# A change to a kernel

A Trainium2 kernel in raw Bass. Each change is traced through the code before it is run; then its result is given, and at the end why.

## The inputs

From the reference program:

~~~python
D_MODEL = 1024
BATCH = 1
SEQ = 512
DEPTH = 2
GRID_W = 64
Q_BLOCK = 128
ROPE_THETA = 10000.0
EPS = 1e-6
GQA_HEADS = 8
GQA_KV_HEADS = 2
GQA_GROUP = GQA_HEADS // GQA_KV_HEADS
GQA_HEAD_DIM = 64
GQA_WIDTH = GQA_HEADS * GQA_HEAD_DIM
GQA_KV_WIDTH = GQA_KV_HEADS * GQA_HEAD_DIM
MLA_HEADS = 8
MLA_Q_RANK = 256
MLA_KV_RANK = 128
MLA_NOPE_DIM = 64
MLA_ROPE_DIM = 32
MLA_V_DIM = 64
MLA_QK_DIM = MLA_NOPE_DIM + MLA_ROPE_DIM
MLA_WIDTH = MLA_HEADS * MLA_V_DIM
MIX_WIDTH = GQA_WIDTH + MLA_WIDTH
IN_SIZES = (GQA_WIDTH, GQA_KV_WIDTH, GQA_KV_WIDTH, MLA_Q_RANK, MLA_KV_RANK + MLA_ROPE_DIM)
IN_WIDTH = sum(IN_SIZES)
IN_OFFSETS = tuple(int(v) for v in np.cumsum(IN_SIZES)[:-1])
MEM_TOKENS = 256
MEM_HEADS = 4
MEM_HEAD_DIM = 128
MEM_WIDTH = MEM_HEADS * MEM_HEAD_DIM
N_EXPERTS = 16
EXPERT_FF = 512
EC_CAPACITY_FACTOR = 2
CHUNK = 64
D_MIX = D_MODEL
A_WIDTH = D_MIX // 4
A_HEADS = 4
A_HEAD_DIM = A_WIDTH // A_HEADS
A_BLOCK = 128
POOL_WINDOWS = (2, 4, 8, 16)
def setup_inputs(seed=0):
    out = dict(first_inputs(seed))
    for name, value in second_inputs(seed + 1).items():
        if name != "x":
            out[name + "_2"] = value
    return out
def setup_inputs(seed=0):
    import zlib
    import numpy as np
    out = dict(_drawn_inputs(seed))
    spreads = {}
    factors = {'ln_mem': 7.04, 'ln_mem_kv': 4.555, 'a_vnorm_g_2': 4.468, 'conv_b_2': 2.714}
    for name, (base, spread) in spreads.items():
        noise = np.random.default_rng([zlib.crc32(name.encode()), seed]).standard_normal(out[name].shape)
        drawn = base * np.exp(spread * noise) if base else spread * noise
        out[name] = __import__('jax').numpy.asarray(drawn.astype(out[name].dtype))
    for name, factor in factors.items():
        out[name] = (out[name] * factor).astype(out[name].dtype)
    return out
~~~

## The kernel

This version passes the check below. Parts that the changes do not touch are left out, as marked.

~~~python
from contextlib import ExitStack
import concourse.bass as bass
from concourse import mybir
F32 = mybir.dt.float32
F32R = mybir.dt.float32r
ALU = mybir.AluOpType
ACT = mybir.ActivationFunctionType
AX = mybir.AxisListType
EPS = 1e-6
KB = 1024
NT = 4
D = 1024
NSTAGE = 6
NW = 3
LAG = 5
V1 = dict(ln_mix=(0, 8), ln_mem=(8, 8), ln_mem_kv=(16, 8), ln_ffn=(24, 8), qn=(32, 1), kn=(33, 1),
          mla_q=(34, 2), mla_kv=(36, 1), on=(37, 8))
NV1 = 45
V2 = dict(norm1=(0, 8), a_vnorm=(8, 2), b_scale=(10, 2), c_norm=(12, 4), norm2=(16, 8),
          conv_w=(24, 132), conv_b=(156, 44))
NV2 = 200
NV = 2 * (NV1 + NV2)
# ... lines 23 to 25 left out
    def __init__(self, eng):
        self.eng, self.used, self.val = eng, False, None
class DTok:
    def __init__(self, sem, val):
        self.sem, self.val = sem, val
class Prog:
    NAMES = ("pe", "act", "dve", "pool", "sp")
    def __init__(self, nc, ctx):
        self.nc, self.ctx = nc, ctx
        self.q = {e: [] for e in self.NAMES}
        self.sems = {e: ctx.enter_context(nc.semaphore(f"s_{e}")) for e in self.NAMES if e != "sp"}
        self.dsems, self.dcount = {}, {}
    def op(self, eng, fn, *waits):
        t = Tok(eng)
        if eng == "pool" and fn is not None:
            waits = waits + tuple(self.last("pool"))
        self.q[eng].append((fn, self.flat(waits), t))
        return t
    def flat(self, waits):
        out = []
        for w in waits:
            if w is None:
                continue
            if isinstance(w, (list, tuple)):
                out += self.flat(w)
            else:
                if isinstance(w, Tok):
                    w.used = True
                out.append(w)
        return out
    def dma(self, eng, sem, fn, *waits):
        if sem not in self.dsems:
            self.dsems[sem] = self.ctx.enter_context(self.nc.semaphore(f"d_{sem}"))
            self.dcount[sem] = 0
        self.dcount[sem] += 16
        t = DTok(sem, self.dcount[sem])
        self.q[eng].append((fn, self.flat(waits), t))
        return t
    def last(self, *engs):
        out = []
        for e in engs:
            for fn, _, t in reversed(self.q[e]):
                if fn is not None and isinstance(t, Tok):
                    out.append(t)
                    break
        return out
    def emit(self, block):
# ... lines 73 to 78 left out
        for e, deco in (("pe", block.tensor), ("act", block.scalar), ("dve", block.vector),
                        ("pool", block.gpsimd), ("sp", block.sync)):
            def body(eng, e=e):
                seen = {}
                for fn, waits, t in self.q[e]:
# ... lines 84 to 87 left out
                    for k, v in need.items():
                        if seen.get(k, 0) < v:
                            eng.wait_ge(self.dsems[k[2:]] if k.startswith("d_") else self.sems[k], v)
                            seen[k] = v
                    if fn is None:
# ... lines 93 to 100 left out
    def __init__(self, ap):
        self.ap, self.held, self.free = ap, False, []
def build(nc, x_in, mem_in, wpk, wg, wu, wd, vecs_in, c0_in, rope1_in, rope2_in, dtab_in, pool_in, sgu_in,
          fing_in, out):
    ctx = ExitStack()
    with ctx:
        P = Prog(nc, ctx)
        B0 = 16512
        names = [0]
        def at(name, off, shape, dt=F32):
            names[0] += 1
            return nc.alloc_sbuf_tensor_at(f"{name}_{names[0]}", shape, dt, offset=B0 + off)
        OX, OH, OA, OST, OWH, OWL, OT, OC = (k * KB for k in (0, 16, 48, 136, 160, 172, 184, 196))
        banks = [Bank(ctx.enter_context(nc.psum_tensor(f"ps{i}", [128, 512], F32))) for i in range(8)]
        turn = [0]
        def bank():
            for _ in range(8):
                b = banks[turn[0] % 8]
                turn[0] += 1
                if not b.held:
                    b.held = True
                    return b
            raise RuntimeError("no bank")
        def release(b, *toks):
            b.held, b.free = False, list(toks)
# ... lines 126 to 130 left out
        cosg = at("cosg", OC + 1408, [128, 512])
# ... lines 132 to 140 left out
        RT = c0[:, C_RT:C_RT + 128]
# ... lines 142 to 144 left out
        mhalf = c0[:, C_MH:C_MH + 16]
        def pe_mm(o, l, r, start, stop, *w, skip=False):
            return P.op("pe", lambda e: e.matmul(o, l, r, start=start, stop=stop, skip_group_check=skip), *w)
        def pe_tr(o, i, *w, n=128):
            return P.op("pe", lambda e: e.transpose(o, i, ident[0:n, 0:n]), *w)
        def act(o, i, f=ACT.Copy, *w, **kw):
            return P.op("act", lambda e: e.activation(o, i, f, **kw), *w)
        def tt(o, a, b, op, *w, eng="dve"):
            return P.op(eng, lambda e: e.tensor_tensor(o, a, b, op), *w)
        def ts(o, a, s1, op0, *w, s2=None, op1=None, eng="dve"):
            if op1 is None:
                return P.op(eng, lambda e: e.tensor_scalar(o, a, s1, None, op0), *w)
            return P.op(eng, lambda e: e.tensor_scalar(o, a, s1, s2, op0, op1), *w)
        def stt(o, a, s, b, op0, op1, *w, eng="dve"):
            return P.op(eng, lambda e: e.scalar_tensor_tensor(out=o, in0=a, scalar=s, in1=b, op0=op0, op1=op1), *w)
        def cp(o, i, *w, eng="dve"):
            return P.op(eng, lambda e: e.tensor_copy(o, i), *w)
        def f(ap):
            return ap.bitcast(F32)
# ... lines 164 to 166 left out
        NCH = wpk.shape[0]
        cs = dict(cur=0, loaded=0, split=0, limit=NCH, wfree=None)
        ch_dma, ch_split, ch_rel = {}, {}, {}
        def ch_load(*w):
            i = cs["loaded"]
            if i >= min(NCH, cs["limit"]):
                return
            cs["loaded"] += 1
            s = stage[i % NSTAGE]
            ch_dma[i] = P.dma("sp", f"st{i % NSTAGE}", lambda e: e.dma_start(s[:, :], wpk[i]),
                              ch_split.get(i - NSTAGE), *w)
        def ch_do_split():
            i = cs["split"]
            if i >= min(NCH, cs["limit"]) or (i >= NW and i - NW not in ch_rel):
                return False
            while cs["loaded"] <= i:
                ch_load()
            cs["split"] += 1
            s, h, lo = stage[i % NSTAGE], whi[i % NW], wlo[i % NW]
            rel = ch_rel.get(i - NW)
            a = act(h[:, :], s[:, :], ACT.Copy, ch_dma[i], rel, cs["wfree"])
            b = tt(lo[:, :], s[:, :], f(h[:, :]), ALU.subtract, a, ch_dma[i], rel, cs["wfree"])
            ch_split[i] = [a, b]
            ch_load()
            return True
        def chunk():
            i = cs["cur"]
            cs["cur"] += 1
            while cs["split"] <= i + 2:
                if not ch_do_split():
                    break
            assert cs["split"] > i
            return i, whi[i % NW], wlo[i % NW], ch_split[i]
        def ch_done(i, tok):
            ch_rel[i] = tok
# ... lines 202 to 215 left out
        def tm(acts, atoks, ntile, emit_out, before={}):
            K = len(acts)
            bs = [bank() for _ in range(ntile)]
            for c in range(K // 2):
                if c in before:
                    before[c]()
                i, wh, wl, tk = chunk()
                for m in range(ntile):
                    if (c, m) in before:
                        before[c, m]()
                    for kk in range(2):
                        k = 2 * c + kk
                        h, lo = wh[:, kk * 512:(kk + 1) * 512], wl[:, kk * 512:(kk + 1) * 512]
                        a, al = (y[:, m * 128:(m + 1) * 128] for y in acts[k])
                        for n, (l, r) in enumerate(((a, h), (a, lo), (al, h))):
                            t = pe_mm(bs[m].ap[:, :], l, r, k == 0 and n == 0, k == K - 1 and n == 2, tk,
                                      bs[m].free if k == 0 else None, atoks[k])
                    if c == K // 2 - 1:
                        emit_out(m, bs[m], t)
                ch_done(i, t)
        def parts(hi, lo, n):
            return [(hi[:, k, :], lo[:, k, :]) for k in range(n)]
        def rsqrt(col, n, *w):
            a = ts(st[:, col:col + n], st[:, col:col + n], EPS, ALU.add, *w, eng="pool")
            return tt(st[:, col:col + n], st[:, col:col + n], mhalf[:, 0:n] if n <= 16 else None, ALU.pow, a, eng="pool")
        xt = [[], [], [], []]
        sst = [[], [], [], []]
        stfree = {}
        def squares(m, h, junk, *w):
            return act(junk, x[:, m, h * 512:(h + 1) * 512], ACT.Square, *w, scale=1.0 / 32.0,
                       accum_out=st[:, 4 * h + m:4 * h + m + 1])
        def row_scale(m):
            o = st[:, 8 + m:9 + m]
            a = ts(o, st[:, m:m + 1], EPS, ALU.add, sst[m], s2=st[:, 4 + m:5 + m], op1=ALU.add, eng="pool")
            return tt(o, o, mhalf[:, 0:1], ALU.pow, a, eng="pool")
        def norm_row(m, free):
            r = row_scale(m)
            return ts(xn[:, m, :], x[:, m, :], st[:, 8 + m:9 + m], ALU.mult, r, xt[m], free)
        def to_features(src, stoks, ntile, gcol, hi, lo, dfree):
            toks = []
            N = ntile * 128
# ... lines 257 to 268 left out
        def two(src, hi, lo, stok, dfree, eng="dve"):
            a = act(hi, src, ACT.Copy, stok, dfree)
            d = tt(lo, src, f(hi), ALU.subtract, a, stok, dfree, eng=eng)
            return [a, d]
        def stat(tiles, toks, rhs, col, n, *w):
            b = bank()
            for m in range(NT):
                for i, s in enumerate(tiles):
                    t = pe_mm(b.ap[:, m * n:(m + 1) * n], s[:, m * 128:(m + 1) * 128], rhs, i == 0,
                              i == len(tiles) - 1, toks[i], b.free)
            return b, t
        def spread(col, n, ind, then):
            def rows():
# ... lines 282 to 284 left out
                def turned():
                    b = bank()
                    for m in range(NT):
                        t = pe_mm(b.ap[:, m * 128:(m + 1) * 128], rb[:, m * 128:(m + 1) * 128], ident, True, True, d,
                                  b.free if m == 0 else None)
                    rbs.append((rb, t))
                    stfree[col] = t
                    then(b, t)
# ... lines 293 to 295 left out
        def barrier():
            return P.last("pe", "act", "dve", "pool")
        def add_to_x(m, h, b, t):
            o = x[:, m, h * 512:(h + 1) * 512]
            d = tt(o, o, b.ap[:, :], ALU.add, t, xt[m])
            a = squares(m, h, b.ap[:, :], d)
            release(b, a)
            return d, a
        def residual(h, ahead=True):
            def go(m, b, t):
                if h == 0:
                    newx[m], news[m] = [], []
                d, a = add_to_x(m, h, b, t)
                newx[m].append(d)
                news[m].append(a)
                if h == 1:
                    xt[m], sst[m] = newx[m], news[m]
                    if ahead:
                        norm_ahead(m)
            return go
        newx, news = {}, {}
        xnt = {}
        def norm_ahead(m):
            if m == 0:
                xnt["free"] = barrier()
            else:
                xnt[m - 1] = norm_row(m - 1, xnt["free"])
            if m == NT - 1:
                xnt[m] = norm_row(m, xnt["free"])
        later = []
        def tick():
            cur = later[:]
            del later[:]
            for fn in cur:
                fn()
        def flush():
            while later:
                tick()
        for m in range(NT):
            xt[m] = [P.dma("sp", f"x{m}", lambda e, m=m: e.dma_start(x[:, m, :], x_in[m * 128:(m + 1) * 128, :]))]
        cd = [P.dma("act", "c0", lambda e: e.dma_start(c0[:, :], c0_in)),
              P.dma("act", "vec", lambda e: e.dma_start(vecs[:, :], vecs_in))]
        for j in range(NSTAGE):
            ch_load()
        rope_d = [P.dma("sp", "rope", lambda e, i=i, t=t: e.dma_start(t[:, :], rope1_in[i]))
                  for i, t in enumerate((cosg, sing, mcs))]
        for m in range(NT):
            sst[m] = [squares(m, h, xn[:, m, h * 512:(h + 1) * 512], xt[m]) for h in range(2)]
            xnt[m] = None
        for e in ("pe", "act", "dve", "pool"):
            P.op(e, None, cd)
        for m in range(NT):
            xnt[m] = norm_row(m, sst[m])
        for _ in range(2):
            ch_do_split()
        def attention(pairs, nk, Pr, PT, done, ptfree):
            KT = nk // 128
            U = [(p, h, qt) for p in range(len(pairs)) for h in range(len(pairs[p])) for qt in range(NT)]
            per = len(pairs[0]) * NT
            s1, s2 = {}, {}
            prfree = {}
            nP, nPT = len(Pr), len(PT)
            def S(u):
                p, h, qt = U[u]
                terms, v, tok, vtok, scale = pairs[p][h]
                b = bank()
                for n, (q, k) in enumerate(terms):
                    t = pe_mm(b.ap[:, 0:nk], q[:, qt * 128:(qt + 1) * 128], k, n == 0, n == len(terms) - 1, tok, b.free)
                c = 64 + 4 * (u % 8)
                rc = total(u - 2)
                mx = P.op("dve", lambda e: e.tensor_reduce(st[:, c:c + 1], b.ap[:, 0:nk], AX.X, ALU.max), t,
                          s2.get(u - 8))
                shares(u - 2, rc)
                ng = ts(st[:, c + 1:c + 2], st[:, c:c + 1], -scale, ALU.mult, mx)
                pr = Pr[u % nP]
                ex = act(pr, b.ap[:, 0:nk], ACT.Exp, ng, t, prfree.get(u - nP), bias=st[:, c + 1:c + 2], scale=scale,
                         accum_out=st[:, c + 2:c + 3])
                release(b, ex, mx)
                s1[u] = ex
            def total(u):
                c = 64 + 4 * (u % 8)
                return u in s1 and P.op("dve", lambda e: e.reciprocal(st[:, c + 3:c + 4], st[:, c + 2:c + 3]), s1[u])
            def shares(u, rc):
                c = 64 + 4 * (u % 8)
                if u in s1:
                    s2[u] = ts(Pr[u % nP], Pr[u % nP], st[:, c + 3:c + 4], ALU.mult, rc, s1[u])
            pt_tok = {}
            def T(u):
                p, h, qt = U[u]
                g = u // NT
                b = bank()
                pr = Pr[u % nP]
                for kt in range(KT):
                    t = pe_tr(b.ap[:, kt * 128:(kt + 1) * 128], pr[:, kt * 128:(kt + 1) * 128], s2[u],
                              b.free if kt == 0 else None)
                prfree[u] = t
                o = PT[g % nPT][:, :, qt * 128:(qt + 1) * 128]
                i = b.ap[:, 0:nk].rearrange("p (k q) -> p k q", k=KT)
                e = act(o, i, ACT.Copy, t, ptfree.get(g - nPT))
                release(b, e)
                pt_tok.setdefault(g, []).append(e)
            def PV(p):
                b = bank()
                hs = pairs[p]
                for kt in range(KT):
                    for h in range(len(hs)):
                        g = p * len(hs) + h
                        v, vtok = hs[h][1](kt), hs[h][3]
                        o = b.ap[64 * h:64 * h + 64, :] if len(hs) == 2 else b.ap[:, :]
                        t = pe_mm(o, v, PT[g % nPT][:, kt, :], kt == 0, kt == KT - 1, pt_tok[g], vtok, b.free)
                for h in range(len(hs)):
                    ptfree[p * len(hs) + h] = t
                done(p, b, t)
            for i in range(len(U) + LAG):
                if i < len(U):
                    S(i)
                elif i - 2 < len(U):
                    shares(i - 2, total(i - 2))
                tick()
                if i - LAG >= 0 and (i - LAG) % per == per - 1 and (i - LAG) // per < len(pairs):
                    PV((i - LAG) // per)
                if 0 <= i - 3 < len(U):
                    T(i - 3)
        def mixer(l, bar):
            vo = l * NV1
            A = lambda name, off, shape, dt=F32: at(name, OA + off, shape, dt)
            qs = [A(f"qs{i}", (16 + 2 * i if i < 4 else 2 * i) * KB, [128, 512], F32R) for i in range(8)]
            kh = [A(f"kh{i}", (4, 24)[i] * KB, [128, 512], F32R) for i in range(2)]
            kl = [A(f"kl{i}", (6, 26)[i] * KB, [128, 512], F32R) for i in range(2)]
            vg = A("vg", 28 * KB, [128, 4, 128])
            ckh = A("ckh", 30 * KB, [128, 1, 512], F32R)
            ckl = A("ckl", 32 * KB, [128, 1, 512], F32R)
            krope = A("krope", 34 * KB, [128, 512])
            cqh = A("cqh", 36 * KB, [128, 2, 512], F32R)
            cql = A("cql", 40 * KB, [128, 2, 512], F32R)
            vm = A("vm", 44 * KB, [128, 4, 512])
            Pr = [A(f"Pr{i}", 52 * KB + 2 * KB * i, [128, 512]) for i in range(4)]
            PT = [A(f"PT{i}", (60, 68, 34)[i] * KB, [128, 4, 512]) for i in range(3)]
            slot = [OA + 76 * KB, OA + 80 * KB, OA + 84 * KB, OA + 44 * KB, OA + 48 * KB]
            raw = [at(f"raw{i}", o, [128, 512]) for i, o in enumerate(slot)]
            sq = [at(f"sq{i}", o + 2 * KB, [128, 512]) for i, o in enumerate(slot)]
            oT = A("oT", 0, [128, 8, 512])
            ygh = A("ygh", 16 * KB, [128, 4, 512], F32R)
            ygl = A("ygl", 24 * KB, [128, 4, 512], F32R)
            tmp = [at(f"tmp{i}", OT + 2 * KB * i, [128, 512]) for i in range(6)]
            rbs[:] = [(tmp[4], bar), (tmp[5], bar)]
            mq = at("mq", OH, [128, 8, 512])
            mk = at("mk", OH + 16 * KB, [128, 8, 512])
            ht, trl = to_features(xn, xnt, NT, vo + V1["ln_mix"][0], hTh, hTl, bar)
            hT = parts(hTh, hTl, 8)
            rawfree, sqfree, tmpfree = {}, {}, {}
            def proj(slot):
                b, t = fm(hT, ht)
                c = act(raw[slot][:, :], b.ap[:, :], ACT.Copy, t, rawfree.get(slot), bar)
                s = act(sq[slot][:, :], b.ap[:, :], ACT.Square, t, sqfree.get(slot), rawfree.get(slot), bar)
                release(b, c, s)
                return c, s
            def scale_stat(b, t, col, n, mul):
                m = ts(st[:, col:col + NT * n], b.ap[:, 0:NT * n], mul, ALU.mult, t, stfree.get(col),
                       s2=EPS, op1=ALU.add)
                release(b, m)
                return tt(st[:, col:col + NT * n], st[:, col:col + NT * n], mhalf[:, 0:NT * n], ALU.pow, m, eng="pool")
            def lat(slots, toks, col, gcol, hi, lo, scale, out):
                def st1():
                    b, t = stat([sq[s][:, :] for s in slots], [k[1] for k in toks], one, col, 1)
                    for s in slots:
                        sqfree[s] = t
                    r = scale_stat(b, t, col, 1, scale)
                    def fin(b2, t2):
                        for i, s in enumerate(slots):
                            w = stt(tmp[i][:, :], raw[s][:, :], vecs[:, gcol + i:gcol + i + 1], b2.ap[:, :], ALU.mult,
                                    ALU.mult, t2, toks[i][0], tmpfree.get(i))
                            rawfree[s] = w
                            k = two(tmp[i][:, :], hi[:, i, :], lo[:, i, :], w, bar)
                            tmpfree[i] = k
                            out.append(k)
                        release(b2, w)
# ... lines 473 to 488 left out
            def head_tile(slot, col, gcol, j, toks):
                c, s = proj(slot)
                tick()
                def st1():
                    b, t = stat([sq[slot][:, :]], [s], b64, col, 2)
                    r = scale_stat(b, t, col, 2, 1.0 / 64)
                    def st2(b2, t2):
# ... lines 496 to 498 left out
                        def st3():
                            b3 = bank()
                            t3 = pe_mm(b3.ap[:, :], RT, raw[slot][:, :], True, True, w, b3.free)
                            d1 = tt(sq[slot][:, :], b3.ap[:, :], sing[:, :], ALU.mult, t3, t, rope_d)
                            release(b3, d1)
                            d2 = tt(raw[slot][:, :], raw[slot][:, :], cosg[:, :], ALU.mult, w, t3, rope_d, eng="pool")
                            d3 = tt(raw[slot][:, :], raw[slot][:, :], sq[slot][:, :], ALU.add, d1, d2)
                            def st4():
                                for g in range(2):
# ... lines 508 to 510 left out
                                    if j is None:
                                        hs = [act(kh[g][r_, :], src, ACT.Copy, d3, bar, trl) for r_ in (r, o)]
                                        ls = [tt(kl[g][r_, :], src, f(kh[g][r, :]), ALU.subtract, hs[0], bar, trl)
                                              for r_ in (r, o)]
                                    else:
                                        y = qs[2 * j + g]
                                        hs = [act(y[r, :], src, ACT.Copy, d3, bar, trl)]
                                        ls = [tt(y[o, :], src, f(y[r, :]), ALU.subtract, hs[0], bar, trl)]
                                    toks.extend(hs + ls)
                                rawfree[slot] = [d3, toks[:]]
                            later.append(st4)
                            sqfree[slot] = d3
                        later.append(st3)
                    spread(col, 2, r, st2)
# ... lines 525 to 530 left out
            hdone = t
            vT = PT[0][:, 0, :]
            va = act(vT, b.ap[:, :], ACT.Copy, t, bar)
            release(b, va)
            tick()
            vgt = []
            def turn_v():
                b = bank()
                for m in range(NT):
                    t = pe_tr(b.ap[:, m * 128:(m + 1) * 128], vT[:, m * 128:(m + 1) * 128], va, b.free)
                vgt.append(act(vg[:, :, :], b.ap[:, :].rearrange("p (m v) -> p m v", m=4), ACT.Copy, t, bar))
                release(b, vgt[0])
# ... lines 543 to 545 left out
            for h in range(8):
                b = bank()
                n = 0
                for k, (i, wh, wl, tk) in enumerate((c0_, c1_)):
                    hh, ll = wh[:, h * 128:(h + 1) * 128], wl[:, h * 128:(h + 1) * 128]
                    for lw, r in ((hh, cqh[:, k, :]), (hh, cql[:, k, :]), (ll, cqh[:, k, :])):
                        t = pe_mm(b.ap[:, :], lw, r, n == 0, n == 5, tk, cqt, b.free)
                        n += 1
                e = act(mq[0:64, h, :], b.ap[0:64, :], ACT.Copy, t, hdone)
# ... lines 555 to 562 left out
            for p in range(4):
                b = bank()
                hh, ll = wh[:, p * 128:(p + 1) * 128], wl[:, p * 128:(p + 1) * 128]
                for n, (lw, r) in enumerate(((hh, ckh[:, 0, :]), (hh, ckl[:, 0, :]), (ll, ckh[:, 0, :]))):
                    t = pe_mm(b.ap[:, :], lw, r, n == 0, n == 2, tk, ckt, b.free)
                e0 = act(mk[0:64, 2 * p, :], b.ap[0:64, :], ACT.Copy, t, hdone)
                e1 = act(mk[0:64, 2 * p + 1, :], b.ap[64:128, :], ACT.Copy, t, hdone)
                release(b, e0, e1)
                for h, e in ((2 * p, e0), (2 * p + 1, e1)):
                    k2 = cp(mk[64:128, h, :], krope[64:128, :], krt, a3, hdone, eng="pool")
                    mkt.append([e, k2])
            flush()
            vmt = []
            for m in range(NT):
                b = bank()
                a, al = ckh[:, 0, m * 128:(m + 1) * 128], ckl[:, 0, m * 128:(m + 1) * 128]
                for n, (lw, r) in enumerate(((a, wh[:, 512:1024]), (a, wl[:, 512:1024]), (al, wh[:, 512:1024]))):
                    t = pe_mm(b.ap[:, :], lw, r, n == 0, n == 2, tk, ckt, b.free)
                vmt.append(act(vm[:, m, :], b.ap[:, :], ACT.Copy, t, bar, [rawfree[3], rawfree[4], sqfree[3], sqfree[4]]))
                release(b, vmt[-1])
            ch_done(i, t)
            latent_done = t
            pairs = []
            for p in range(4):
                pairs.append([([(qs[2 * p + h], kh[p // 2][:, :]), (qs[2 * p + h], kl[p // 2][:, :])],
                               lambda kt, j=p // 2: vg[:, kt, 64 * j:64 * j + 64], [qtok[p], ktok], vgt, 64 ** -0.5)
                              for h in range(2)])
            for p in range(4):
                pairs.append([([(mq[:, 2 * p + h, :], mk[:, 2 * p + h, :])],
                               lambda kt, j=2 * p + h: vm[:, kt, 64 * j:64 * j + 64],
                               [mqt[2 * p + h], mkt[2 * p + h]], vmt, 96 ** -0.5) for h in range(2)])
            ot = []
            sbank = [None, None]
            yt = [None] * 8
            sqp = [raw[0], sq[0], raw[1], sq[1]]
            sqpf = [[rawfree[0], sqfree[0]], [rawfree[0], sqfree[0]], [rawfree[1], sqfree[1]],
                    [rawfree[1], sqfree[1]]]
            fins = []
            def done(p, b, t):
                e = act(oT[:, p, :], b.ap[:, :], ACT.Copy, t, trl)
                sb_ = sqp[p % 4]
                s_ = act(sb_[:, :], b.ap[:, :], ACT.Square, t, sqpf[p % 4])
                release(b, e, s_)
                ot.append(e)
                g = p // 4
                hi, lo = (ygh, ygl) if g == 0 else (hTh[:, 4:8, :], hTl[:, 4:8, :])
                def sums():
                    if p % 4 == 0:
                        sbank[g] = bank()
                    b = sbank[g]
                    for m in range(NT):
                        t = pe_mm(b.ap[:, m:m + 1], sb_[:, m * 128:(m + 1) * 128], one, p % 4 == 0 and m == 0,
                                  p % 4 == 3 and m == 3, s_, b.free, skip=True)
                    sqpf[p % 4] = [t]
                    if p % 4 == 3:
                        r = scale_stat(b, t, 16 + 4 * g, 1, 1.0 / 512)
                        def fin(b2, t2):
                            fr = [qkdone[g], latent_done, krt, P.last("pool")]
                            if g == 0:
                                rs = raw[2][:, :]
                                t2 = act(rs, b2.ap[:, :], ACT.Copy, t2, rawfree[2])
                                release(b2, t2)
                            else:
                                rs = b2.ap[:, :]
                            def fin1(j):
                                i = 4 * g + j
                                gc = vo + V1["on"][0] + i
                                w = stt(tmp[j][:, :], oT[:, i, :], vecs[:, gc:gc + 1], rs, ALU.mult,
                                        ALU.mult, t2, ot[i], tmpfree.get(j))
                                yt[i] = two(tmp[j][:, :], hi[:, j, :], lo[:, j, :], w, fr, ("pool", "dve")[g])
                                tmpfree[j] = yt[i]
                                if g == 0 and j < 3:
                                    later.append(lambda: fin1(j + 1))
                                elif j < 3:
                                    fin1(j + 1)
                                elif g == 1:
                                    release(b2, w)
                            fin1(0)
                        spread(16 + 4 * g, 1, r, fin)
                if p == 3:
                    qkdone[0] = t
                if p == 7:
                    qkdone[1] = t
                later.append(sums)
            qkdone = [None, None]
            attention(pairs, 512, [p[:, :] for p in Pr], PT, done, {-1: [latent_done] + P.last("pool")})
            abar = barrier()
            acts = parts(ygh, ygl, 4) + parts(hTh, hTl, 8)[4:]
            class Lazy:
                def __getitem__(self, k):
                    assert yt[k] is not None
                    return yt[k]
            rows, turned = memory_prep(l, abar)
            def more():
                flush()
                rows()
            tm(acts, Lazy(), NT, residual(0), {(0, 1): tick, 1: tick, (1, 2): tick, 3: more})
            prep = turned()
            tm(acts, Lazy(), NT, residual(1))
            return prep
        def memory_prep(l, bar):
            vo = l * NV1
            A = lambda name, off, shape, dt=F32: at(name, OA + off, shape, dt)
            mx = A("mx", 32 * KB, [128, 2, D])
            mj = A("mj", 40 * KB, [128, 2, D])
            mTh = A("mTh", 48 * KB, [128, 8, 256], F32R)
            mTl = A("mTl", 56 * KB, [128, 8, 256], F32R)
# ... lines 670 to 672 left out
            def rows():
                for m in range(2):
                    c = 12 + m
                    a = act(mj[:, m, :], mx[:, m, :], ACT.Square, md[m], bar, scale=1.0 / 32.0, accum_out=st[:, c:c + 1])
                    r = rsqrt(c, 1, a)
                    out.append(ts(mj[:, m, :], mx[:, m, :], st[:, c:c + 1], ALU.mult, r, a))
            def turned():
                mt, _ = to_features(mj, out, 2, vo + V1["ln_mem_kv"][0], mTh, mTl, bar)
                return parts(mTh, mTl, 8), mt
            return rows, turned
        def memory(l, bar, prep):
            vo = l * NV1
            A = lambda name, off, shape, dt=F32: at(name, OA + off, shape, dt)
            qT = A("qT", 16 * KB, [128, 4, 512])
            kT = A("kT", 24 * KB, [128, 4, 256])
            V = A("V", 28 * KB, [128, 2, 512])
            Pr = [A(f"mP{i}", 32 * KB + KB * i, [128, 256]) for i in range(4)]
            PT = [A(f"mPT{i}", 36 * KB + 4 * KB * i, [128, 2, 512]) for i in range(3)]
            mT, mt = prep
# ... lines 692 to 694 left out
            cs["limit"] = cs["cur"] + 17
            kt = []
            for j in range(4):
                b, t = fm(mT, mt, N=256)
                kt.append(act(kT[:, j, :], b.ap[:, 0:256], ACT.Copy, t, bar))
                release(b, kt[-1])
            ht, _ = to_features(xn, xnt, NT, vo + V1["ln_mem"][0], hTh, hTl, bar)
            vt = []
            def vout(m, b, t):
                vt.append(act(V[:, m, :], b.ap[:, :], ACT.Copy, t, bar))
                release(b, vt[-1])
            tm(mT, mt, 2, vout)
            hT = parts(hTh, hTl, 8)
            qt = []
            for j in range(4):
                b, t = fm(hT, ht)
                qt.append(act(qT[:, j, :], b.ap[:, :], ACT.Copy, t, bar))
                release(b, qt[-1])
            hdone = t
            pairs = [[([(qT[:, j, :], kT[:, j, :])], lambda kk, j=j: V[:, kk, 128 * j:128 * j + 128],
                       [qt[j], kt[j]], vt, 128 ** -0.5)] for j in range(4)]
            ot = []
            def done(p, b, t):
                a = act(hTh[:, p, :], b.ap[:, :], ACT.Copy, t, hdone)
                d = tt(hTl[:, p, :], b.ap[:, :], f(hTh[:, p, :]), ALU.subtract, a, t, hdone)
                release(b, a, d)
                ot.append([a, d])
            attention(pairs, 256, [p[:, :] for p in Pr], PT, done, {})
            tm(hT[0:4], ot, NT, residual(0))
            tm(hT[0:4], ot, NT, residual(1))
            return early, early_d
        def expert_chunks(l):
            out = []
            for j in range(8):
                for kc in range(4):
                    for src in (wg, wu):
                        for e in (2 * j, 2 * j + 1):
                            out.append(src[l, e, kc * 256:(kc + 1) * 256, :].rearrange("(k p) n -> p k n", p=128))
                for k in range(4):
                    for e in (2 * j, 2 * j + 1):
                        out.append(wd[l, e, k * 128:(k + 1) * 128, :])
            return out
        def moe(l, bar, early):
            vo = l * NV1
            A = lambda name, off, shape, dt=F32: at(name, OA + off, shape, dt)
            SelT = [A(f"SelT{i}", (16 + 2 * i) * KB, [128, 512], F32R) for i in range(2)]
            Yh = [A(f"Yh{i}", (20 + 4 * i) * KB, [128, 1024], F32R) for i in range(2)]
            Yl = [at(f"Yl{i}", OT + 4 * i * KB, [128, 1024], F32R) for i in range(2)]
            xnh = at("xnh", OWH, [128, NT, D], F32R)
# ... lines 744 to 754 left out
            T = lambda name, off, shape, dt=F32: at(name, OT + off, shape, dt)
# ... lines 756 to 769 left out
            NS = len(slots)
            assert (len(chunks) - NS) % NS == 10
            def load(free):
                i = ld["n"]
                ld["n"] += 1
                s, src = slots[i % NS], chunks[i]
                d = s[:, :] if src.ndim == 2 else s[:, :].rearrange("p (k n) -> p k n", k=2)
                cdma[i] = P.dma("sp", f"ms{i % NS}", lambda e: e.dma_start(d, src), free)
            def wchunk():
                i = ld["c"]
                ld["c"] += 1
                return i, slots[i % NS], cdma[i]
            def wdone(i, t):
                if ld["n"] < len(chunks):
                    load(t)
                elif i < len(chunks) - NS + NSTAGE:
                    cs["limit"] = NCH
                    ch_load(t)
                elif l == 1 and i == len(chunks) - 4:
                    lnf[:] = [slots[i % NS], P.dma("sp", "lnf", lambda e: e.dma_start(lnf[0][:, :], fing_in[0]), t)]
            lnf = [None, None]
# ... lines 791 to 805 left out
            for _ in range(8):
                load(P.last("pe", "act", "dve"))
            z1 = P.op("pool", lambda e: e.memset(ones[:, :], 1.0), bar)
            xp = []
            for m in range(NT):
                a = act(xnh[:, m, :], xn[:, m, :], ACT.Copy, xnt[m], router)
                xp.append([a, tt(xnl[:, m, :], xn[:, m, :], f(xnh[:, m, :]), ALU.subtract, a, trl, eng="pool")])
            v = b.ap[:, 0:64].rearrange("p (m e) -> p m e", m=4)
            mx = P.op("dve", lambda e: e.tensor_reduce(st[:, 16:20], v, AX.X, ALU.max), t)
            def bc(ap):
                return ap.unsqueeze(2).to_broadcast([128, 4, 16])
# ... lines 817 to 827 left out
            for _ in range(8):
                w = P.op("dve", lambda e: e.max(m8[:, :], work[:, :]), w)
                w = P.op("dve", lambda e: e.match_replace(work[:, :], m8[:, :], work[:, :], -1.0), w)
            w = ts(mask[:, :], work[:, :], 0.0, ALU.is_lt, w)
# ... lines 832 to 844 left out
            def select(j):
                s4 = Sel[j % 2][:, :, :].rearrange("p m (e s) -> p m e s", e=2)
                sel_t[j] = []
                for e in range(2):
                    pb = posT[:, :, 2 * j + e:2 * j + e + 1].to_broadcast([128, 4, 64])
                    ib = iota.unsqueeze(1).to_broadcast([128, 4, 64])
                    sel_t[j].append(tt(s4[:, :, e, :], pb, ib, ALU.is_equal, pt, sel_free.get(j - 2), bar))
            def gather(j):
                for half in range(2):
                    b = bank()
                    o = slice(half * 512, half * 512 + 512)
                    for m in range(NT):
                        for n, xs in enumerate((xnh, xnl)):
                            t = pe_mm(b.ap[:, :], Sel[j % 2][:, m, :], xs[:, m, o], m == 0 and n == 0,
                                      m == NT - 1 and n == 1, sel_t[j], xp[m], b.free)
                    e = act(xg[:, o], b.ap[:, :], ACT.Copy, t, xg_free[0], bar)
                    release(b, e)
                    xg_t[half] = e
# ... lines 863 to 895 left out
            def gate_up(j):
                G, U = bank(), bank()
                for kc in range(4):
                    for o in (G, U):
                        A_, B_ = wchunk(), wchunk()
# ... lines 901 to 916 left out
            def tact(j):
                b = bank()
                for fi in range(4):
                    t = pe_tr(b.ap[:, fi * 128:(fi + 1) * 128], hact[:, fi * 128:(fi + 1) * 128], act_t[j], b.free)
                e = act(hT[:, :, :], b.ap[:, :].rearrange("p (a s) -> p a s", a=4), ACT.Copy, t, hfree[0], bar)
                release(b, e)
                hT_t[j] = e
            def down(j):
                Ys = [bank(), bank()]
                for k in range(4):
                    A_, B_ = wchunk(), wchunk()
# ... lines 928 to 964 left out
            def last_norms(m):
                if l == 0:
                    norm_ahead(m)
                    return
                for i in ([m - 1] if m else []) + ([m] if m == NT - 1 else []):
                    r = row_scale(i)
                    t = stt(x[:, i, :], x[:, i, :], st[:, 8 + i:9 + i], lnf[0][:, :], ALU.mult, ALU.mult, r, xt[i],
                            sst[i], lnf[1])
                    xt[i] = [t]
                    sst[i] = [squares(i, h, xn[:, i, h * 512:(h + 1) * 512], t, xp, sel_free[7], P.last("pe"))
                              for h in range(2)]
                    norm_ahead(i)
# ... lines 977 to 997 left out
        def mixer2(l, bar):
            vo = 2 * NV1 + l * NV2
            A = lambda name, off, shape, dt=F32: at(name, OA + off, shape, dt)
# ... lines 1001 to 1009 left out
            V = A("V", 52 * KB, [128, 4, 512])
# ... lines 1011 to 1075 left out
            def means(j):
                X, a, c = xb[j], ps2[0], ps2[1]
                W = slice(16, 528)
                def sh(ap, r0, r1, n):
                    return ap[r0:r1, 16 - n:528 - n]
# ... lines 1081 to 1091 left out
                def blend():
                    b = bank()
                    t = pe_mm(b.ap[:, :], bw[:, j, :], c[:, W], True, True, d, sgd, b.free)
                    pfree[0] = t
                    gc = vo + V2["b_scale"][0] + j
                    a_ = act(X[:, W], b.ap[:, :], ACT.Copy, t, d, scale=vecs[:, gc:gc + 1])
                    release(b, a_)
                    yf[2 + j] = (X[:, W], a_)
                    if j == 0:
                        later.append(lambda: means(1))
# ... lines 1102 to 1105 left out
            def rot(n, dst, c):
                b3 = bank()
                t3 = pe_mm(b3.ap[:, :], RT, dst, True, True, c, b3.free)
                i = n % 2
                d1 = tt(rt[i][:, :], b3.ap[:, :], sing[:, :], ALU.mult, t3, rfree.get(i), bar)
                release(b3, d1)
                d2 = tt(dst, dst, cosg[:, :], ALU.mult, c, t3)
                d3 = tt(dst, dst, rt[i][:, :], ALU.add, d1, d2)
                rfree[i] = d3
                qk_t[n] = d3
            def intra(h, then):
                toks = []
                r0 = 64 * (h % 2)
                for j in range(4):
                    W = 512 - 128 * j
                    b = bank()
                    t = pe_mm(b.ap[:, 0:W], k[r0:r0 + 64, h // 2, j * 128:(j + 1) * 128], q[r0:r0 + 64, h // 2, j * 128:512],
                              True, True, qk_t[2 * (h // 2)], qk_t[2 * (h // 2) + 1], b.free)
                    d = tt(Ar[h % 2][j][:, :], b.ap[:, 0:W], dt_[:, h, 0:W], ALU.mult, t, dtt, arfree.get(h - 2), trl)
                    release(b, d)
                    toks.append(d)
                later.append(lambda: then(toks))
            arfree = {}
            def pair(p):
                def second(t0):
                    intra(2 * p + 1, lambda t1: values(p, [t0, t1]))
                intra(2 * p, second)
# ... lines 1133 to 1157 left out
                        def scaled(b2, t2):
                            gc = vo + V2["c_norm"][0] + p
                            w = stt(i0[:, :], i0[:, :], vecs[:, gc:gc + 1], b2.ap[:, :], ALU.mult, ALU.mult, t2, d)
                            release(b2, w)
                            w = stt(g[:, p, :], i0[:, :], 0.5, g[:, p, :], ALU.mult, ALU.mult, w, gt[p])
                            ifree[p] = w
                            yf[4 + p] = (g[:, p, :], w)
                            if hdone:
                                part(4 + p)
# ... lines 1167 to 1170 left out
            def part(n):
                src, tok = yf[n]
                yt[n] = two(src, hTh[:, n, :], hTl[:, n, :], tok, hdone)
# ... lines 1174 to 1184 left out
            def vout(m, b, t):
                vt.append(act(V[:, m, :], b.ap[:, :], ACT.Copy, t, bar))
                release(b, vt[-1])
# ... lines 1188 to 1194 left out
                def turn(n=n, dst=dst, c=c):
                    rot(n, dst, c)
                    if n % 2:
                        later.append(lambda: pair(n // 2))
# ... lines 1199 to 1222 left out
                def __getitem__(self, i):
                    assert yt[i] is not None, i
                    return yt[i]
# ... lines 1226 to 1237 left out
            def conv(j, dst, fr):
                b, t = fm(hT, ht)
                w = [vecs[:, vo + V2["conv_w"][0] + 44 * n + j:vo + V2["conv_w"][0] + 44 * n + j + 1] for n in range(3)]
                bb = vecs[:, vo + V2["conv_b"][0] + j:vo + V2["conv_b"][0] + j + 1]
                c = act(dst[:, :], b.ap[:, :], ACT.Identity, t, fr, bar, bias=bb, scale=w[2])
                d = stt(dst[:, 1:512], b.ap[:, 0:511], w[1], dst[:, 1:512], ALU.mult, ALU.add, c, t)
                d = stt(dst[:, 2:512], b.ap[:, 0:510], w[0], dst[:, 2:512], ALU.mult, ALU.add, d)
                release(b, d)
                return d
# ... lines 1247 to 1264 left out
            def final(m):
                r = row_scale(m)
                t = stt(xn[:, m, :], x[:, m, :], st[:, 8 + m:9 + m], fg[:, :], ALU.mult, ALU.mult, r, xt[m], fd,
                        P.last("pe"))
                od.append(P.dma("sp", f"out{m}", lambda e: e.dma_start(out[m * 128:(m + 1) * 128, :], xn[:, m, :]), t))
            def close(m, b, t):
                go(m, b, t)
                if m:
                    final(m - 1)
# ... lines 1274 to 1288 left out
def _consts(np):
    c0 = np.zeros((128, NC0), np.float32)
    c0[:, C_ID:C_ID + 128] = np.eye(128)
    R = np.zeros((128, 128), np.float32)
# ... lines 1293 to 1303 left out
    def axial(rot):
        ad = rot // 2
        inv = (np.float32(10000.0) ** (-np.arange(0, ad, 2, dtype=np.float32) / np.float32(ad))).astype(np.float32)
        row, col = (t // 64).astype(np.float32), (t % 64).astype(np.float32)
        return np.concatenate([row[:, None] * inv, col[:, None] * inv], axis=1).astype(np.float32)
    rope1 = np.zeros((3, 128, 512), np.float32)
    a = axial(64).T
    rope1[0] = np.tile(np.cos(a), (4, 1))
    rope1[1] = np.tile(np.sin(a), (4, 1))
    a = axial(32).T
    rope1[2, 64:96] = np.tile(np.cos(a), (2, 1))
# ... lines 1315 to 1318 left out
    rope2 = np.stack([np.tile(np.cos(a), (4, 1)), np.tile(np.sin(a), (4, 1))]).astype(np.float32)
# ... lines 1320 to 1332 left out
def kernel(**inputs):
# ... lines 1334 to 1337 left out
    I = {k: np.asarray(v) for k, v in inputs.items()}
    def fmc(w):
        return w.reshape(-1, 128, w.shape[1]).transpose(1, 0, 2).reshape(128, -1)
    def tmc(w):
        return [fmc(w[256 * c:256 * c + 256, 512 * h:512 * h + 512]) for h in range(w.shape[1] // 512)
                for c in range(w.shape[0] // 256)]
    def cols(w, *ns):
        return [fmc(w[:, n:n + 128]) for n in ns]
# ... lines 1346 to 1375 left out
    def vec(a):
        vs.append(a.reshape(-1, 128).T)
# ... lines 1378 to 1406 left out
    for name, a in order.items():
        a = np.ascontiguousarray(a)
        arrays[f"in_{name}"] = a
        args.append(nc.dram_tensor(f"in_{name}", a.shape, _mybir.dt.from_np(a.dtype), kind="ExternalInput").ap())
    args.append(nc.dram_tensor("out_0", (512, 1024), F32, kind="ExternalOutput").ap())
# ... lines 1412 to 1415 left out
~~~

## The check

Each version is built for the chip and then run in the instruction-level simulator with its race detector on. The run must end, and the outputs must be finite and agree with the reference within bounds. A version can fail by a data race, a semaphore race, a deadlock, NaN or inf, wrong values, a read of memory that it has not written, or a refusal by the build. The simulator fills memory that was never written with NaN and refuses most reads of bytes that still belong to an earlier tile. The race detector takes semaphore waits and drains, with what follows from them, as order. Queue order serves between TensorE's matmuls and transposes, except in the row-tile case below; on another engine it does not order a compute instruction's write after an earlier compute instruction's read, whatever the distance. It also counts as data races, when nothing orders them, two engines on one PSUM bank and 32-partition quadrant, reads included; two matmuls from different row tiles of one tiling mode into one bank and quadrant; and two Pool instructions in which different Q7 cores both read or both write the same 16 partitions, the cores being counted from each operand's start partition. A wait on an engine's compute instruction covers its earlier compute instructions. Most reads of SBUF or PSUM bytes last written under another tensor's name are refused, padding included.

## Change 1, to the kernel above

~~~diff
--- before.py
+++ after.py
@@ -348,12 +348,12 @@
             xnt[m] = norm_row(m, sst[m])
         for _ in range(2):
             ch_do_split()
-        def attention(pairs, nk, Pr, PT, done, ptfree):
+        def attention(pairs, nk, Pr, PT, done, ptfree, step, prfree={}):
             KT = nk // 128
             U = [(p, h, qt) for p in range(len(pairs)) for h in range(len(pairs[p])) for qt in range(NT)]
             per = len(pairs[0]) * NT
             s1, s2 = {}, {}
-            prfree = {}
+            prfree = {u - len(Pr): w for u, w in prfree.items()}
             nP, nPT = len(Pr), len(PT)
             def S(u):
                 p, h, qt = U[u]
@@ -394,26 +394,33 @@
                 e = act(o, i, ACT.Copy, t, ptfree.get(g - nPT))
                 release(b, e)
                 pt_tok.setdefault(g, []).append(e)
-            def PV(p):
-                b = bank()
+            vb = {}
+            def PV(p, kt):
+                if kt == 0:
+                    vb[p] = bank()
+                b = vb[p]
                 hs = pairs[p]
+                for h in range(len(hs)):
+                    g = p * len(hs) + h
+                    v, vtok = hs[h][1](kt), hs[h][3]
+                    o = b.ap[64 * h:64 * h + 64, :] if len(hs) == 2 else b.ap[:, :]
+                    t = pe_mm(o, v, PT[g % nPT][:, kt, :], kt == 0, kt == KT - 1, pt_tok[g], vtok, b.free)
+                if kt == KT - 1:
+                    for h in range(len(hs)):
+                        ptfree[p * len(hs) + h] = t
+                    done(p, b, t)
+            plan = {}
+            for p in range(len(pairs)):
                 for kt in range(KT):
-                    for h in range(len(hs)):
-                        g = p * len(hs) + h
-                        v, vtok = hs[h][1](kt), hs[h][3]
-                        o = b.ap[64 * h:64 * h + 64, :] if len(hs) == 2 else b.ap[:, :]
-                        t = pe_mm(o, v, PT[g % nPT][:, kt, :], kt == 0, kt == KT - 1, pt_tok[g], vtok, b.free)
-                for h in range(len(hs)):
-                    ptfree[p * len(hs) + h] = t
-                done(p, b, t)
-            for i in range(len(U) + LAG):
+                    plan.setdefault(per * (p + 1) - 1 + LAG + (step * kt if p < len(pairs) - 1 else kt), []).append((p, kt))
+            for i in range(max(plan) + 1):
                 if i < len(U):
                     S(i)
                 elif i - 2 < len(U):
                     shares(i - 2, total(i - 2))
                 tick()
-                if i - LAG >= 0 and (i - LAG) % per == per - 1 and (i - LAG) // per < len(pairs):
-                    PV((i - LAG) // per)
+                for p, kt in plan.get(i, []):
+                    PV(p, kt)
                 if 0 <= i - 3 < len(U):
                     T(i - 3)
         def mixer(l, bar):
@@ -429,8 +436,8 @@
             cqh = A("cqh", 36 * KB, [128, 2, 512], F32R)
             cql = A("cql", 40 * KB, [128, 2, 512], F32R)
             vm = A("vm", 44 * KB, [128, 4, 512])
-            Pr = [A(f"Pr{i}", 52 * KB + 2 * KB * i, [128, 512]) for i in range(4)]
-            PT = [A(f"PT{i}", (60, 68, 34)[i] * KB, [128, 4, 512]) for i in range(3)]
+            Pr = [A(f"Pr{i}", (30, 32, 42, 86)[i] * KB, [128, 512]) for i in range(4)]
+            PT = [A(f"PT{i}", (60, 68, 34, 52)[i] * KB, [128, 4, 512]) for i in range(4)]
             slot = [OA + 76 * KB, OA + 80 * KB, OA + 84 * KB, OA + 44 * KB, OA + 48 * KB]
             raw = [at(f"raw{i}", o, [128, 512]) for i, o in enumerate(slot)]
             sq = [at(f"sq{i}", o + 2 * KB, [128, 512]) for i, o in enumerate(slot)]
@@ -645,7 +652,8 @@
                     qkdone[1] = t
                 later.append(sums)
             qkdone = [None, None]
-            attention(pairs, 512, [p[:, :] for p in Pr], PT, done, {-1: [latent_done] + P.last("pool")})
+            attention(pairs, 512, [p[:, :] for p in Pr], PT, done, {-2: [latent_done] + P.last("pool")}, 2,
+                      {3: [rawfree[2], sqfree[2]]})
             abar = barrier()
             acts = parts(ygh, ygl, 4) + parts(hTh, hTl, 8)[4:]
             class Lazy:
@@ -719,7 +727,7 @@
                 d = tt(hTl[:, p, :], b.ap[:, :], f(hTh[:, p, :]), ALU.subtract, a, t, hdone)
                 release(b, a, d)
                 ot.append([a, d])
-            attention(pairs, 256, [p[:, :] for p in Pr], PT, done, {})
+            attention(pairs, 256, [p[:, :] for p in Pr], PT, done, {}, 1)
             tm(hT[0:4], ot, NT, residual(0))
             tm(hT[0:4], ot, NT, residual(1))
             return early, early_d
~~~

### Trace

**1. The hunks.**
- `attention` gains `step` and `prfree`. The seed is rekeyed with `{u - len(Pr): w ...}`. It touches the waits of the exponentials.
- `PV(p)` becomes `PV(p, kt)`. One PSUM bank per pair is kept in `vb[p]`, and a `plan` table spreads the KT steps over iterations. The loop bound becomes `max(plan) + 1`.
- `Pr` in `mixer` moves from OA+52, 54, 56, 58 KB to OA+30, 32, 42, 86 KB.
- `PT` in `mixer` gains a fourth buffer at 52 KB.
- The mixer call changes: ptfree key -1 becomes -2, step is 2, and the seed is `{3: [rawfree[2], sqfree[2]]}`.
- The memory call gets step 1.

**2. The plan in the mixer.** There are 8 pairs of 2 heads, so `per` = 8, U has 64 units and KT = 4. Pair p has its steps at 8p+12, +14, +16, +18. Pair 0 gets 12, 14, 16, 18. Pair 3 gets 36, 38, 40, 42. Pair 7 takes the unit step and gets 68, 69, 70, 71. The last T of pair p is T(8p+7) at i = 8p+10, so `pt_tok[g]` is complete by 8p+12. The next pair starts at 8p+20, after 8p+18, so only one `vb` bank is held at a time. With `sbank` held too, six of the eight banks stay free. No "no bank" error follows.

**3. Reuse of PT.** Does T(u) overwrite a PT that PV has yet to read? Group g+4 reuses the slot of g. For g = 2p its first T is at i = 4(2p+4)+3 = 8p+19, one iteration after the last PV step at 8p+18. By then `ptfree[p * len(hs) + h] = t` has been set, and `ptfree.get(g - nPT)` finds it. The memory call has per = 4, KT = 2 and nPT = 3. Its PV steps fall at 4p+8 and 4p+9, and the first T of g+3 is at 4p+15. Both hold.

**4. PT seeds.** PT[2] covers 34 to 42 KB, over `krope`, `cqh` and half of `cql`. It is first written for g = 2, which looks up 2-4 = -2, the new key. PT[3] covers 52 to 60 KB, which in this mixer were only the old `Pr`. Its first writer is an ACT copy long after ACT's own waits on `bar`.

**5. First writes of the new Pr.**
- Pr[0] and Pr[1] lie on `ckh` (30 to 32) and `ckl` (32 to 34).
- Pr[2] at 42 to 44 lies on the second half of `cql`.
- The last readers are TensorE matmuls queued before S(0). The exponential waits on `t`, a later TensorE token, and a wait covers the earlier ones.
- Pr[3] at 86 to 88 is `sq[2]`. u = 3 looks up 3-4 = -1, and the seed is rekeyed 3-4 = -1, so its frees are waited on.

The start of each buffer is covered.

**6. Who else writes these bytes while attention runs?** `done` and its later closures write `oT` (0 to 16), `ygh`, `ygl`, `hTh`, `hTl`, `raw[0..2]`, `sq[0..1]` and `tmp`.
- `oT[:, 2]` and `oT[:, 3]` lie on `kh[0]` and `kl[0]`, which only units 0 to 15 read. Their copies come at i = 34 and 42.
- `oT[:, 4..7]` lie on `qs[4..7]`, used by units 16 to 31. S(31) is long issued by i = 50.
- `raw[2]` at 84 to 86 receives `rs`. Pr[3] begins at 86, so they are disjoint.
- `ygh` covers 16 to 24, the qs[0..3] area.
- `ygl = A("ygl", 24 * KB, [128, 4, 512], F32R)` has 4·512·4 = 8192 bytes per partition, so it spans 24 to 32 KB. Its rows are 24-26, 26-28, 28-30 and 30-32.

Row 3, `ygl[:, 3, :]`, is exactly the range of Pr[0] at 30 KB. Before the change `ckh` lay there, dead after `latent_done`.

**7. Is Pr[0] still live when `ygl[:, 3, :]` is written?** `done(3, ...)` runs at i = 42 and appends `sums`, which runs in the tick of i = 43. It calls `scale_stat`, then `spread`, whose body is partly left out. `fin` then runs `fin1(0)`, and `later.append(lambda: fin1(j + 1))` moves one j per tick. If `spread` takes two ticks, `fin1(0)` falls at i = 45 and `fin1(3)` at i = 48. The exact tick is not settled by the printed lines, but a shift of a few keeps it well before 63. Pr[0] serves every u divisible by 4, up to u = 60, with T(60) at i = 63. The buffer is in active use.

**8. Does some wait order them?** The write is `two(tmp[j], hi[:, j, :], lo[:, j, :], w, fr, "pool")`. The Pool subtract waits on its ACT copy `a`, on `w` (DVE), and on `fr = [qkdone[0], latent_done, krt, P.last("pool")]`. None of these is the transpose that frees Pr[0] for the unit in flight. `qkdone[0]` is the TensorE token of PV(3)'s last matmul at i = 42.

With `fin1(3)` in the tick of i = 48:
- S(48) has just written its exponential into Pr[0].
- `shares(48, ...)` reads and writes Pr[0] on DVE at i = 50, and waits only on `rc` and `s1[48]`.
- T(48) at i = 51 reads it and waits on `s2[48]`.
- The exponential of u = 52 waits on `ng`, `t` and `prfree.get(48)`.

None of those waits names the Pool subtract. Could a pool token cover it by another path? On the printed lines DVE next waits on Pool through `tmpfree[3]`, or through the `spread` for g = 1, which comes after pair 7 at i = 71. So the Pool write and the later accesses to `Pr[0]` are unordered.

**9. Does another phase save it?** If `fin1(3)` fell at a tick between T(u) and the next S of Pr[0], the next exponential would still lack a wait on Pool. Its write and the Pool write would remain unordered. Every placement before u = 60 therefore has at least one unordered pair. Queue order does not help, because these are different engines.

**10. Remaining places.** `memory_prep` places `mx` at 32 to 40 KB and `mj` at 40 to 48 KB, over Pr[1], PT[2] and Pr[2]. It is given `abar`, taken after attention has been issued; its DMA lines are left out. `ygl[:, 3, :]` is later read by `tm` as an operand. By then Pr[0] has been rewritten by u = 52, 56 and 60, so the values would be wrong or the bytes would belong to another name. Those consequences come after the first clash.

**11. Weighing.** The schedule, banks and PT rotation hold. The fault is Pr[0] placed on row 3 of `ygl`, which is written mid-attention by Pool with no order against the later DVE, ACT and TensorE accesses. In both layers this is met first as a data race. A refused read under another tensor's name is the nearest alternative, if the read of Pr[0] after the Pool write is what gets checked first. The forecast is that the race detector stops the run.

Verdict before the run: it fails with a data race (chance of passing: 3 in 100).

### Result

The version failed with a data race.

~~~text
RaceCondition: Single-core race (core 0)
READ(Pr0_42_90) without proper synchronization with prior op WRITE(ygl_62_110) which is Pool instruction #38, but this READ is only synchronized with Pool instructions through #34.
Prior Instruction I-20036 :  PL TensorTensor wait:S[s_pool]>=32 out=[dt.float32r@ygl_62_110_set+1536:[[2048, 128], [1, 512]]] in=[dt.float32@tmp3_66_114_set:[[512, 128], [1, 512]], dt.float32@ygh_61_109_set+1536:[[2048, 128], [1, 512]]] op=AluOpType.subtract  update:S[s_pool]++1
Current Instruction I-15626 : DVE TensorScalarPtr wait:S[s_dve]>=288 out=[dt.float32@Pr0_42_90_set:[[512, 128], [1, 512]]] in=[dt.float32@Pr0_42_90_set:[[512, 128], [1, 512]], dt.float32@st_10_58_set+67:[[256, 128], [1, 1]]] op0=AluOpType.mult reverse0=False op1=AluOpType.bypass reverse1=False apply_transpose=False is_tensor_scalar_addr=False is_scalar_tensor_tensor=False is_tensor_tensor_scan=False negate_second_output=False  update:S[s_dve]++1
~~~

## Trying a fix

Steps 6 to 8 found it: Pool #38 writes `ygl` row 3 (+1536) over `Pr0`, whose DVE scaling is synchronized only through #34. `Pr[0]` needs bytes free throughout attention. `sq[1]` at 82 KB serves if `done` rotates three square buffers, waits included, and unit 0 waits for its old users.

~~~diff
--- before.py
+++ after.py
@@ -437,5 +437,5 @@
             cql = A("cql", 40 * KB, [128, 2, 512], F32R)
             vm = A("vm", 44 * KB, [128, 4, 512])
-            Pr = [A(f"Pr{i}", (30, 32, 42, 86)[i] * KB, [128, 512]) for i in range(4)]
+            Pr = [A(f"Pr{i}", (82, 32, 42, 86)[i] * KB, [128, 512]) for i in range(4)]
             PT = [A(f"PT{i}", (60, 68, 34, 52)[i] * KB, [128, 4, 512]) for i in range(4)]
             slot = [OA + 76 * KB, OA + 80 * KB, OA + 84 * KB, OA + 44 * KB, OA + 48 * KB]
@@ -602,12 +602,11 @@
             sbank = [None, None]
             yt = [None] * 8
-            sqp = [raw[0], sq[0], raw[1], sq[1]]
-            sqpf = [[rawfree[0], sqfree[0]], [rawfree[0], sqfree[0]], [rawfree[1], sqfree[1]],
-                    [rawfree[1], sqfree[1]]]
+            sqp = [raw[0], sq[0], raw[1]]
+            sqpf = [[rawfree[0], sqfree[0]], [rawfree[0], sqfree[0]], [rawfree[1], sqfree[1]]]
             fins = []
             def done(p, b, t):
                 e = act(oT[:, p, :], b.ap[:, :], ACT.Copy, t, trl)
-                sb_ = sqp[p % 4]
-                s_ = act(sb_[:, :], b.ap[:, :], ACT.Square, t, sqpf[p % 4])
+                sb_ = sqp[p % 3]
+                s_ = act(sb_[:, :], b.ap[:, :], ACT.Square, t, sqpf[p % 3])
                 release(b, e, s_)
                 ot.append(e)
@@ -621,5 +620,5 @@
                         t = pe_mm(b.ap[:, m:m + 1], sb_[:, m * 128:(m + 1) * 128], one, p % 4 == 0 and m == 0,
                                   p % 4 == 3 and m == 3, s_, b.free, skip=True)
-                    sqpf[p % 4] = [t]
+                    sqpf[p % 3] = [t]
                     if p % 4 == 3:
                         r = scale_stat(b, t, 16 + 4 * g, 1, 1.0 / 512)
@@ -654,5 +653,5 @@
             qkdone = [None, None]
             attention(pairs, 512, [p[:, :] for p in Pr], PT, done, {-2: [latent_done] + P.last("pool")}, 2,
-                      {3: [rawfree[2], sqfree[2]]})
+                      {0: [rawfree[1], sqfree[1]], 3: [rawfree[2], sqfree[2]]})
             abar = barrier()
             acts = parts(ygh, ygl, 4) + parts(hTh, hTl, 8)[4:]
~~~

`Pr[0]` at 82 to 84 KB meets neither `raw[1]` (80 to 82), `rs` (84 to 86) nor `Pr[3]`. The seed gives unit 0 key -4. `sums(p)` is emitted well before `done(p + 3)`, so `sqpf[p % 3]` holds the needed TensorE token. The bank's start and stop flags stay on `p % 4`. The remaining risk is a use of `sq[1]` in left-out lines, or a second clash from the moved buffers. A pass is likely. Chance of passing: 87 in 100.

The patched version passed the check.

The run confirms that the patched version, which was not run on a chip, passes the check. The patch cures the fault: `Pr[0]` leaves row 3 of `ygl`, and the longer PV plan and fourth `PT` stay. It gives up the fourth square buffer, so `done(p + 3)` reuses the bytes of `done(p)`, with a wait on their reads. Deferring the write of that row until `Pr[0]` is finished would be another place to mend. The seed for unit 0 was not tested alone.

## Why change 1 failed

Two engines that touch the same SBUF bytes, at least one of them writing, need an order through waits, and queue order gives none between them; that rule comes from the check. Before the change those bytes held `ckh`, dead after `latent_done`, which `fr` waits for.

A chip would be harmed: its engines run independently, and the Trainium skill's architecture page calls unsynchronized access to the same memory a real hazard. Later exponentials would also overwrite `ygl` row 3 before `tm` reads it.

The trace in hindsight. The forecast was right. Step 6 decided it by adding up `ygl` to 32 KB and matching row 3 with `Pr[0]`. Steps 7 to 9 hold on the missing wait between them. Step 7 rested on the left-out body of `spread` for the tick of `fin1(3)`. Its guess of 48 fits `st+67`, which also fits 56, so the unit stays likely. The result settles that the DVE read in `shares` is the reported partner, as step 8 listed. The overwritten row of step 10 was not run as such; the patched version lacks that overlap too, since its `Pr` buffers at 82, 32, 42 and 86 KB lie outside 24 to 32 KB.

To carry over. When a scratch buffer moves onto bytes that looked dead, add up the full byte span of every tensor written or still to be read during its new lifetime, including writes deferred through closures such as `later`. Where two lifetimes overlap, as here, a wait on the earlier tenant is not enough.
